# A change to a kernel

A Trainium2 kernel in raw Bass. Each change is traced through the code before it is run; then its result is given, and at the end why.

## The inputs

From the reference program:

~~~python
D_MODEL = 1024
BATCH = 1
SEQ = 512
DEPTH = 1
N_HEADS = 8
HEAD_DIM = 64
ATT_WIDTH = N_HEADS * HEAD_DIM
PATTERNS = ((128, 1), (512, 4), (2048, 16))
SSM_GROUPS = 16
SSM_GROUP_CH = 16
SSM_WIDTH = SSM_GROUPS * SSM_GROUP_CH
SSM_STATE = 64
D_FF = 2048
CONV_W = 3
IN_WIDTH = 3 * ATT_WIDTH + SSM_WIDTH + 2 * D_MODEL
EPS = 1e-6
NEG_INF = -1e30
DEPTH_2 = 2
MIX_WIDTH = D_MODEL
ATTN_HEADS = 8
ATTN_HEAD_DIM = 64
ATTN_DIM = ATTN_HEADS * ATTN_HEAD_DIM
CONV_DIM = D_MODEL // 4
CONV_WIDTH = 3
POOL_WINDOWS = (2, 4, 8, 16)
N_POOL_GROUPS = len(POOL_WINDOWS)
POOL_DIM = D_MODEL // 4
POOL_GD = POOL_DIM // N_POOL_GROUPS
D_FF_2 = 2816
Q_BLOCK = 128
RMS_EPS = 1e-6
SPLIT_SIZES = (ATTN_DIM, ATTN_DIM, ATTN_DIM, CONV_DIM, CONV_DIM, CONV_DIM, POOL_DIM)
IN_PROJ_WIDTH = sum(SPLIT_SIZES)
SPLIT_POINTS = tuple(int(v) for v in np.cumsum(SPLIT_SIZES)[:-1])
_drawn_inputs = setup_inputs
def setup_inputs(seed=0):
    out = dict(first_inputs(seed))
    for name, value in second_inputs(seed + 1).items():
        if name != "x":
            out[name + "_2"] = value
    return out
def setup_inputs(seed=0):
    import zlib
    import numpy as np
    out = dict(_drawn_inputs(seed))
    spreads = {}
    factors = {'g_mix': 8.0,
     'b_gate': 8.0,
     'a_re': 64.0,
     'a_im': 60.408,
     'log_dt': 64.0,
     'b_re': 64.0,
     'b_im': 64.0,
     'c_re': 64.0,
     'c_im': 64.0,
     'b_glu': 8.0,
     'g_ffn': 6.137,
     'b_conv': 8.0}
    for name, (base, spread) in spreads.items():
        noise = np.random.default_rng([zlib.crc32(name.encode()), seed]).standard_normal(out[name].shape)
        drawn = base * np.exp(spread * noise) if base else spread * noise
        out[name] = __import__('jax').numpy.asarray(drawn.astype(out[name].dtype))
    for name, factor in factors.items():
        out[name] = (out[name] * factor).astype(out[name].dtype)
    return out
~~~

## The kernel

This version passes the check below. Parts that the changes do not touch are left out, as marked.

~~~python
from contextlib import ExitStack
import concourse.bass as bass
from concourse import mybir
F32 = mybir.dt.float32
F32R = mybir.dt.float32r
BF16 = mybir.dt.bfloat16
ALU = mybir.AluOpType
ACT = mybir.ActivationFunctionType
P = 128
T = 512
D = 1024
DC = D // P
# ... lines 13 to 15 left out
TB = T // P
# ... lines 17 to 20 left out
STRIDE = 4
CHUNKS = T // STRIDE
HALF1 = 8
HALF2 = 11
RING = HALF2 * P
IN1, MERGE1, OUT1 = 0, 15, 19
FFN1 = 22
FFN1_HALF = HALF1 + DC // 2
LAYER0 = FFN1 + 2 * FFN1_HALF
FIRST_OF_NORM = 1
# ... lines 31 to 35 left out
COLS = {}
# ... lines 37 to 45 left out
TABS = {}
# ... lines 47 to 53 left out
CONV_STEPS = 2
# ... lines 55 to 60 left out
class Steps:
    def __init__(self, eng, sem):
        self.eng, self.sem, self.at, self.calls = eng, sem, 0, 0
    def __call__(self, ins):
        ins.then_inc(self.sem, 1)
        self.at = self.at + 1
        self.calls += 1
        self.eng.wait_ge(self.sem, self.at)
    def enter(self, i, per_turn):
        start = self.at
        self.at = i * per_turn + start
        return start
def program(nc, d):
    ctx = ExitStack()
    with ctx:
        def sb(name, shape, dt=F32):
            return ctx.enter_context(nc.sbuf_tensor(name, shape, dt))
        def sem(name):
            return ctx.enter_context(nc.semaphore(name))
# ... lines 80 to 84 left out
        u_lo = sb("u_lo", [P, DC, T], F32R)
# ... lines 86 to 94 left out
        mod = sb("mod", [P, 48])
        amp = sb("amp", [P, 16])
        c_act = sb("c_act", [P, 8])
# ... lines 98 to 107 left out
        def slot(n, k=1):
            return arena[:, n * T:(n + k) * T]
# ... lines 110 to 112 left out
        sq, x_acc, std, ux = slots(0, 2), slot(2), slot(3), slots(4, 2)
# ... lines 114 to 133 left out
        def in_h(name, at, shape):
            return nc.alloc_sbuf_tensor_at(name, [P] + shape, F32, offset=h_at + at * T * 4)
        C_grown = in_h("C_grown", 0, [2, SSM_TILES, STRIDE + 1, 32])
        K_small = in_h("K_small", 5, [SSM_TILES, P])
        ada_in_h = in_h("ada_in_h", 5, [3, 2 * D])
# ... lines 139 to 142 left out
        ada_late = in_h("ada_late", 17, [2 * D])
        ada_in_u = nc.alloc_sbuf_tensor_at("ada_in_u", [P, 4, 2 * D], F32, offset=u_at)
# ... lines 145 to 147 left out
        within = f_all[:, 6 * T:8 * T].rearrange("p (i n) -> p i n", i=SSM_TILES)
        B_turn = slot(12, 4).rearrange("p (r i n) -> p r i n", r=2, i=SSM_TILES)
        B_grown = slot(8, 4).rearrange("p (r i m c) -> p r i m c", r=2, i=SSM_TILES, m=STRIDE)
# ... lines 151 to 158 stand in the diff
        unit_bank, stat_bank, score, mix, out_bank = banks[0:2], banks[2], banks[3:5], banks[5:7], banks[7]
        z_bank = banks[3:7]
        consts_loaded = sem("consts_loaded")
        x_loaded = sem("x_loaded")
        cols_loaded, masks_loaded = sem("cols_loaded"), sem("masks_loaded")
        ada_loaded = [sem(f"ada_loaded{i}") for i in range(DC)]
# ... lines 165 to 174 left out
        lo_ready = sem("lo_ready")
        unit_done = sem("unit_done")
        taken = [sem(f"taken{i}") for i in range(2)]
# ... lines 178 to 183 stand in the diff
        sq_ready = sem("sq_ready")
        sq_used = sem("sq_used")
        fsq_ready = sem("fsq_ready")
# ... lines 187 to 212 left out
        sig_ready, ym_done, merged_ready, mhi_ready, m_ready = (
            sem(n) for n in ("sig_ready", "ym_done", "merged_ready", "mhi_ready", "m_ready"))
# ... lines 215 to 222 left out
        vec_step, act_step = sem("vec_step"), sem("act_step")
# ... lines 224 to 226 left out
        def col(name, i=0, n=1):
            return cols[:, bass.ds(COLS[name][0] + i, n)]
        def tab(name, a=0, b=None):
            at, n = TABS[name]
            return tabs[:, at + a:at + (n if b is None else b)]
# ... lines 232 to 237 left out
        def ffn2(l, s, half=0):
# ... lines 239 to 247 left out
        def _(sp_eng):
            e = sp_eng
            e.dma_start(cols[:], d["cols"]).then_inc(cols_loaded, 16)
            def load(p, s, src, n):
                if not isinstance(p, int) or p > 0:
                    e.wait_ge(lo_ready, 2 * p + s - 1)
                e.dma_start(raw[:, s, 0:n], src).then_inc(raw_loaded[s], 16)
            def load_pairs(p0, w, first, pairs):
                n = w.shape[2]
                with e.Fori(0, pairs) as i:
                    for s in range(2):
                        load(p0 + i, s, w[bass.ds(first + 2 * i + s, 1), :, :].rearrange("a p n -> p (a n)"), n)
            for k in range(DC):
                e.dma_start(ada_first[k], d["w_ada"][k]).then_inc(ada_loaded[k], 16)
# ... lines 262 to 265 left out
                if k == 5:
                    for s in range(2):
                        load(0, s, d["w_in"][s], D)
# ... lines 269 to 273 left out
            load_pairs(1, d["w_in"], 2, 1)
            for s in range(2):
                e.wait_ge(taken[s], 2)
            for m in range(STRIDE):
# ... lines 278 to 280 left out
                if m == 1:
                    load_pairs(2, d["w_in"], 4, 1)
            load_pairs(3, d["w_in"], 6, 2)
            e.wait_ge(k_taken, 2)
            for m in range(STRIDE):
                at = 32 * (STRIDE - 1 - m)
                e.dma_start(within[32 * m:32 * m + 32, :, at:P], K_small[0:32, :, 0:P - at]).then_inc(within_loaded, 16)
            load_pairs(5, d["w_in"], 10, MERGE1 - 5)
            e.wait_ge(y_taken, 2)
            for n in range(STRIDE):
# ... lines 291 to 311 stand in the diff
                        e.wait_ge(first_done, 2 * (q - 1) + s + 1)
                    else:
                        e.wait_ge(merged_ready, DC)
                    e.dma_start(first_raw[:, s, :], w[first + s]).then_inc(first_loaded[s], 16)
            def turn_heads(l, j):
# ... lines 317 to 320 left out
                        e.wait_ge(taken[h], mix2(l) + 2 * j + 2)
                for src, out in ((q_st, q_turned), (k_st, k_turned)):
                    for h in range(2):
# ... lines 324 to 331 stand in the diff
            for l in range(LAYERS):
                for s in range(2):
                    for half in range(2):
                        n, p0 = 2 * (2 * l + s) + half, ffn2(l, s, half)
                        skip = 1 - half
                        load_pairs(p0 + skip, d["w_gate_up"], 2 * HALF2 * n + 2 * skip, HALF2 - skip)
                        load_pairs(p0 + HALF2, d["w_down2"], DC * n, DC // 2)
# ... lines 339 to 342 left out
                    if s == 0:
                        for n in range(1, MIX2_IN):
                            for h in range(2):
                                load(mix2(l) + n, h, d["w_in2"][2 * MIX2_IN * l + 2 * n + h], D)
                                if h == 0 and n in (2, 4, 6, 8):
                                    turn_heads(l, n // 2 - 1)
                        load_pairs(mix2(l) + MIX2_IN, d["w_out2"], DC * l, 2)
                        e.wait_ge(cat_ready, 4 * l + 4)
                        load_first(FIRST_OF_NORM + 3 * l + 2, d["w_gate_up"], 4 * HALF2 * (2 * l + 1))
                        load_pairs(mix2(l) + MIX2_IN + 2, d["w_out2"], DC * l + 4, DC // 2 - 2)
# ... lines 353 to 361 left out
        def _(e):
# ... lines 363 to 373 left out
            for l in range(LAYERS):
                for s in range(2):
                    for half in range(2):
                        p0, skip = ffn2(l, s, half), 1 - half
# ... lines 378 to 385 left out
        def _(e):
            def unit(p, s, hi, lo, ks, bank=None, first=0, before=None, signal=True, free=1):
                bank = unit_bank[s] if bank is None else bank
# ... lines 389 to 441 left out
            def norm(r):
# ... lines 443 to 448 left out
                token_sums(out_bank, 1, f_sq, 2).then_inc(sums_ready, 1)
# ... lines 450 to 485 left out
            def mixer2(l):
# ... lines 487 to 498 left out
                def head_pair(j):
                    J = HEAD_PAIRS * l + j
# ... lines 501 to 552 left out
                for m in range(2):
                    e.wait_ge(pool_in, 2 * l + m + 1)
                    e.matmul(score[m][:], pool_w[:, m, :], pooled[:, m, :], start=True, stop=True).then_inc(pool_done, 1)
# ... lines 556 to 559 left out
                        e.wait_ge(cat_ready, 4 * l + c - HEAD_PAIRS + 1)
                with e.Fori(0, DC // 2) as i:
                    unit(pm + MIX2_IN + i, 0, from_h, from_h_lo, EIGHT,
# ... lines 563 to 582 stand in the diff
                        e.wait_ge(x_added, c + 1)
# ... lines 584 to 590 stand in the diff
                for m in range(4):
                    t = 4 * n + m
                    mm = e.transpose(bank[:, m * P:(m + 1) * P],
                                     B_grown[:, t // SSM_TILES, t % SSM_TILES, :, :].rearrange("p m c -> p (m c)"),
                                     tab("ident"))
# ... lines 596 to 598 left out
            def inputs():
                e.wait_ge(B_ready, 4)
                e.wait_ge(us_chunked, 16 * 4 * STRIDE)
                for n, bank in enumerate((*score, *mix)):
                    for m in range(4):
                        i = 4 * (n % 2) + m
                        mm = e.matmul(bank[:, m * P:(m + 1) * P], B_turn[:, n // 2, i, :], us_chunk[:, i, :],
                                      start=True, stop=True)
                    mm.then_inc(bu_done, 1)
            def within_stride(n):
# ... lines 609 to 611 left out
                for m in range(4):
                    for part in range(2):
                        mm = e.matmul(stat_bank[0:32, m * P:(m + 1) * P], B_grown[:, part, 4 * n + m, 0, :],
# ... lines 615 to 617 left out
            def outputs(n):
# ... lines 619 to 622 left out
                for m in range(4):
                    i, at = 4 * n + m, m * P
# ... lines 625 to 658 left out
            for j in range(HEAD_PAIRS):
# ... lines 660 to 670 left out
                for n, (p, s) in enumerate(((1, 1), (2, 0), (2, 1), (3, 0))):
# ... lines 672 to 686 left out
            for m in range(2):
                for k in range(2):
                    mm = e.matmul(score[m][:], tab("w_glu", 256 * k + P * m, 256 * k + P * m + P),
                                  gelu_y[:, k, :], start=k == 0, stop=k == 1)
                mm.then_inc(glu_done, 1)
# ... lines 692 to 716 stand in the diff
            e.wait_ge(sq_ready, DC)
            token_sums(out_bank, 1, sq[:, 1, :], 2).then_inc(x1_sums, 1)
            keep_warm(4)
            e.wait_ge(x1_inverse, 1)
            for b in range(TB):
                mm = e.matmul(stat_bank[:, b * P:(b + 1) * P], inv_f[:, b:b + 1].broadcast_to([P, P]), tab("ident"),
# ... lines 723 to 727 left out
            for c in EIGHT:
                e.wait_ge(u1_full, c + 1)
                for s in range(2):
                    mm = e.matmul(score[s][:], first_raw[:, s, c * P:(c + 1) * P], u1[:, c, :], start=c == 0,
# ... lines 732 to 734 left out
            for half in range(2):
                p0 = FFN1 + half * FFN1_HALF
                if half == 0:
                    unit(p0 + 1, 0, from_u, from_u_lo, EIGHT, before=lambda c: e.wait_ge(u_ready, DC + c + 1))
                    in_unit(p0 + 1, 1)
# ... lines 740 to 745 stand in the diff
                for s_ffn in range(2):
                    k_norm = 2 * s_ffn
                    for half in range(2):
# ... lines 749 to 752 left out
                        with e.Fori(2 - 2 * half, HALF2) as i:
# ... lines 754 to 760 left out
        def _(e):
# ... lines 762 to 764 left out
            def refill(p, s, n=D):
# ... lines 766 to 768 left out
                e.activation(w_hi[:, s, 0:n], raw[:, s, 0:n], ACT.Copy).then_inc(hi_ready, 1)
            def square(q, c):
                if c >= 2:
                    e.wait_ge(sq_used, 1 + DC * q + c - 1)
                e.activation(sq[:, c % 2, :], x[:, c, :], ACT.Square).then_inc(sq_ready, 1)
            def token_root(out, src):
                e.activation(out, src, ACT.Sqrt, bias=eps[:], scale=1.0 / D).then_inc(root_ready, 1)
# ... lines 776 to 782 left out
            def norm(r, p, part, g):
# ... lines 784 to 798 left out
                for c in range(DC):
                    e.wait_ge(x_ready, DC * r + c + 1)
                    e.activation(u_all[:, c, :], x[:, c, :], ACT.Identity,
                                 scale=col("norm_g", 2 * r * DC + c)).then_inc(u_full, 1)
                    e.wait_ge(u_full, DC * r + c + 1)
                    e.activation(u_hi[:, c, :], u_all[:, c, :], ACT.Copy).then_inc(uhi_ready, 1)
# ... lines 805 to 810 left out
                e.activation(rstd[:], mix[1][:], ACT.Copy).then_inc(rstd_ready, 1)
            def post_gain(r):
                table, at = (cols, COLS["norm_g"][0]) if r % 3 == 2 else (half_g, 0)
                return lambda c: table[:, bass.ds(at + (2 * r - 1) * DC + c, 1)]
            def root():
                e.activation(std, stat_bank[:], ACT.Sqrt, bias=eps[:], scale=1.0 / D).then_inc(std_ready, 1)
            def shifted(n, shift):
                e.wait_ge(mod_ready, n + 1)
                for c in range(DC):
                    e.wait_ge(ux_ready, DC * n + c + 1)
                    e.activation(u_hi[:, c, :], ux[:, c % 2, :], ACT.Identity,
                                 bias=mod[:, shift + c:shift + c + 1]).then_inc(uhi_ready, 1)
            e.wait_ge(cols_loaded, 16)
            e.activation(c_act[:], col("c", 0, 8), ACT.Silu).then_inc(cact_ready, 1)
            e.activation(co[:, 0, :], col("log_dt", 0, 8), ACT.Exp).then_inc(ssm_act, 1)
            e.wait_ge(ssm_vec, 1)
            e.activation(co[:, 3, :], co[:, 1, :], ACT.Exp)
            e.activation(co[:, 7, :], co[:, 5, :], ACT.Sin)
            e.activation(co[:, 8, :], co[:, 6, :], ACT.Sin).then_inc(ssm_act, 1)
            e.wait_ge(x_loaded, 16)
# ... lines 831 to 844 stand in the diff
                e.activation(slot(12 + n), bank[:], ACT.Copy).then_inc(B_ready, 1)
            for s in range(2):
                refill(IN1 + 1, s)
                e.activation(us[:, s, :].rearrange("p (s k) -> p s k", s=STRIDE),
                             unit_bank[s].rearrange("p (k s) -> p s k", s=STRIDE), ACT.Copy).then_inc(taken[s], 1)
            def stage_q():
                e.activation(q_st, unit_bank[0][:], ACT.Copy, scale=-ATT_SCALE).then_inc(taken[0], 1)
            refill(in_pair(0, 1), 0)
            stage_q()
            def gate(s, g):
                settled()
                e.activation(gates[:, bass.ds(g, 1), :].rearrange("p a t -> p (a t)"), unit_bank[s][:],
                             ACT.Identity, bias=col("b_gate", g)).then_inc(taken[s], 1)
            def take_out(j):
                e.wait_ge(pv_done, j + 1)
                e.activation(h_hi[:, 7 + j, :], out_bank[:], ACT.Copy).then_inc(ohi_ready, 1)
            def heads(j):
# ... lines 862 to 875 left out
                e.activation(k_st, unit_bank[1][:], ACT.Copy).then_inc(taken[1], 1)
                if j:
                    take_out(j - 1)
                else:
                    for n, bank in enumerate((*score, *mix)):
                        e.wait_ge(bu_done, n + 1)
                        e.activation(f[:, n, :], bank[:], ACT.Copy).then_inc(bu_ready, 1)
                refill(in_pair(j, 2), 0)
                e.activation(vT_st, unit_bank[0][:], ACT.Copy).then_inc(taken[0], 1)
                for n, (p, s) in enumerate(((2, 1), (3, 0), (3, 1), (4, 0))):
# ... lines 886 to 894 left out
                    if j == 0 and n < 2:
                        e.wait_ge(k_done, n + 1)
                        e.activation(K_small[0:32, 4 * n:4 * n + 4, :].rearrange("p i n -> p (i n)"),
                                     stat_bank[0:32, :], ACT.Copy).then_inc(k_taken, 1)
                    if last and n in (1, 2):
                        e.wait_ge(y_done, n)
                        e.activation(y_chunk[:, 4 * n - 4:4 * n, :].rearrange("p i k -> p (i k)"), stat_bank[:],
                                     ACT.Copy).then_inc(y_taken, 1)
# ... lines 903 to 910 left out
            refill(MERGE1, 0, 6 * P)
            gate(0, 3 * HEAD_PAIRS + 2)
            for m in range(2):
                e.wait_ge(glu_done, m + 1)
                e.activation(glu_s[:, m, :], score[m][:], ACT.Sigmoid, bias=col("b_glu", m)).then_inc(glu_ready, 1)
            for m in range(2):
                e.wait_ge(yy_ready, m + 1)
                e.activation(h_hi[:, 5 + m, :].rearrange("p (k s) -> p k s", s=STRIDE),
                             ssm_y[:, m, :].rearrange("p (s k) -> p k s", s=STRIDE), ACT.Copy).then_inc(yhi_ready, 1)
            refill(MERGE1, 1, 6 * P)
            gate(1, 3 * HEAD_PAIRS + 3)
            by_branch = gates.rearrange("p (g c) t -> p g c t", g=2)
            def merge(i, n):
                for s in range(2):
                    g = by_branch[:, :, bass.ds(2 * i + s, 1), :].rearrange("p g a t -> p g (a t)")
                    settled()
                    e.activation(g, g, ACT.Sigmoid).then_inc(sig_ready, 1)
                for s in range(2):
                    refill(MERGE1 + i + 1, s, n)
# ... lines 930 to 940 stand in the diff
                        refill(p0 + c // 2 + 1, c % 2)
# ... lines 942 to 948 stand in the diff
            squares_along(0, OUT1, DC - 1)
            e.wait_ge(x1_summed, 1)
            e.activation(root_f, f_sum, ACT.Sqrt, bias=eps[:], scale=1.0 / D).then_inc(x1_root, 1)
            e.wait_ge(mod_ready, 2)
            for c in range(DC):
                e.wait_ge(ux_ready, DC + c + 1)
                e.activation(u1[:, c, :], ux[:, c % 2, :], ACT.Identity,
                             bias=mod[:, 24 + c:25 + c]).then_inc(u1_full, 1)
                e.wait_ge(u1_full, c + 1)
                e.activation(u_hi[:, c, :], u1[:, c, :], ACT.Copy).then_inc(uhi_ready, 1)
                if c == 1:
                    refill(FFN1 + 1, 1)
            e.preload_act_table_set("silu_and_others")
            for half in range(2):
                p0 = FFN1 + half * FFN1_HALF
                def hidden1(i, first=False):
                    banks = score if first else unit_bank
                    if not first:
                        refill(p0 + i + 1, 0)
                    if first:
                        e.wait_ge(first_done, 1)
                    else:
                        e.wait_ge(unit_done, 2 * (p0 + i) + 1)
                    e.wait_ge(prep_ready, 2)
                    e.activation(a_pad[:, 2:T + 2], banks[0][:], ACT.Copy).then_inc(first_taken if first else taken[0], 1)
                    e.wait_ge(conv_ready, HALF1 * half + i + 1)
                    e.activation(ffn_s, ffn_u, ACT.Silu).then_inc(silu_ready, 1)
                    if first:
                        e.wait_ge(first_taken, 2)
                    else:
                        refill(p0 + i + 1, 1)
                        e.wait_ge(taken[1], p0 + i + 2)
                        settled()
                    e.activation(h_hi[:, bass.ds(i, 1), :].rearrange("p a t -> p (a t)"), ffn_h,
                                 ACT.Copy).then_inc(hhi_ready, 1)
# ... lines 984 to 993 left out
            for l in range(LAYERS):
                for s_ffn in range(2):
                    e.preload_act_table_set("silu_and_others")
                    r = 3 * l + 2 * s_ffn + 1
                    for half in range(2):
                        p0 = ffn2(l, s_ffn, half)
                        h0 = 16 + 44 * l + 22 * s_ffn + HALF2 * half
                        def hidden(i, n, ahead=True):
# ... lines 1002 to 1011 left out
                            e.activation(h_hi[:, bass.ds(i, 1), :].rearrange("p a t -> p (a t)"), ffn_h,
                                         ACT.Copy).then_inc(hhi_ready, 1)
# ... lines 1014 to 1032 left out
                    for j in range(HEAD_PAIRS):
                        J = HEAD_PAIRS * l + j
                        def sizes(h):
                            at = 16 * J + 2 * TB * h
# ... lines 1037 to 1041 left out
                        def logs(h):
                            at = 16 * J + 2 * TB * h
                            for n in range(TB):
                                az = softp[:, TB - 1 - n, 0:(n + 1) * P]
                                e.wait_ge(act_step, at + n + 1)
                                e.activation(az, az, ACT.Exp, scale=-1.0).then_inc(act_step, 1)
                            for n in range(TB):
                                az = softp[:, TB - 1 - n, 0:(n + 1) * P]
                                e.wait_ge(act_step, at + TB + n + 1)
# ... lines 1051 to 1072 left out
                        e.activation(h_hi[:, j, :], out_bank[:], ACT.Copy).then_inc(ohi2_ready, 1)
                    for m in range(2):
                        e.wait_ge(conv2_ready, 2 * l + m + 1)
                        e.activation(h_hi[:, 4 + m, :], cx[:, 2 + m, :], ACT.Copy).then_inc(chi_ready, 1)
                    for m in range(2):
                        e.wait_ge(pool_done, 2 * l + m + 1)
                        settled()
                        e.activation(h_hi[:, 6 + m, :], score[m][:], ACT.Identity,
                                     scale=col("pool_scale", 2 * l + m)).then_inc(phi_ready, 1)
# ... lines 1082 to 1085 left out
        def _(e):
# ... lines 1087 to 1092 left out
            def flat(ap):
                return ap.rearrange("p a t -> p (a t)")
# ... lines 1095 to 1170 left out
            def grow(out, n, re, im, conj):
# ... lines 1172 to 1175 left out
                p1, p2 = (arena[:, at * T:at * T + 128 * n].rearrange("p (i m c) -> p i m c", i=SSM_TILES, m=n)
                          for at in (21, 23))
# ... lines 1178 to 1188 left out
            grow(B_grown, STRIDE, b_bar[:, 0, :, :], b_bar[:, 1, :, :], False)
            e.sem_inc(B_padded, 1)
            e.wait_ge(masks_loaded, 16)
# ... lines 1192 to 1206 stand in the diff
                for c in range(DC):
                    if c >= 2:
                        e.wait_ge(u_ready, DC * n + c - 1)
# ... lines 1210 to 1214 left out
            def shift_lo(n, c, shift):
                e.wait_ge(uhi_ready, DC * n + c + 1)
                e.scalar_tensor_tensor(u_lo[:, c, :], ux[:, c % 2, :], mod[:, shift + c:shift + c + 1],
# ... lines 1218 to 1273 left out
            def split_out(j):
                e.wait_ge(ohi_ready, j + 1)
                e.tensor_tensor(h_lo[:, j, :], out_bank[:], as32(h_hi[:, 7 + j, :]), ALU.subtract).then_inc(o_taken, 1)
            def heads(j):
# ... lines 1278 to 1291 left out
                def take_probs(n):
# ... lines 1293 to 1296 left out
                    e.tensor_copy(pT(h, b).rearrange("p i t -> p (i t)"), mix[h][:, 0:(b + 1) * P]).then_inc(
# ... lines 1298 to 1306 left out
                e.tensor_copy(v_nat.rearrange("p i d -> p (i d)"), out_bank[:]).then_inc(v_ready, 1)
# ... lines 1308 to 1323 left out
            for m in range(2):
                e.scalar_tensor_tensor(ssm_y[:, m, :], us[:, m, :], col("d_skip", m), y_raw[:, m, :], ALU.mult,
# ... lines 1326 to 1337 left out
            for i in range(DC // 2):
                for s in range(2):
                    p, c = MERGE1 + i, 2 * i + s
                    g_att = flat(gates[:, bass.ds(c, 1), :])
# ... lines 1342 to 1372 stand in the diff
            e.tensor_reduce(f_sum, out_bank[:, 0:2 * TB].rearrange("p (b n) -> p b n", n=2),
                            mybir.AxisListType.X, ALU.add).then_inc(x1_summed, 1)
            e.wait_ge(x1_root, 1)
            e.reciprocal(inv_f, root_f).then_inc(x1_inverse, 1)
            e.wait_ge(x1_spread, 1)
            for c in range(DC):
                if c >= 2:
                    e.wait_ge(u1_full, c - 1)
                e.scalar_tensor_tensor(ux[:, c % 2, :], x[:, c, :], amp[:, 8 + c:9 + c], stat_bank[:], ALU.mult,
                                       ALU.mult).then_inc(ux_ready, 1)
            for c in range(DC):
                e.wait_ge(uhi_ready, DC + c + 1)
                e.tensor_tensor(u_lo[:, c, :], u1[:, c, :], as32(u_hi[:, c, :]), ALU.subtract).then_inc(u_ready, 1)
            step(e.memset(a_pad[:, 0:2], 0.0))
            e.sem_inc(prep_ready, 1)
            for half in range(2):
                p0 = FFN1 + half * FFN1_HALF
                def hidden1(i, first=False):
                    c = HALF1 * half + i
                    if first:
                        e.wait_ge(first_taken, 1)
                    else:
                        e.wait_ge(taken[0], p0 + i + 2)
                        settled()
                    step(e.tensor_scalar(ffn_u, a_pad[:, 2:T + 2], col("w_conv", c), col("b_conv", c),
                                         ALU.mult, ALU.add))
                    step(e.scalar_tensor_tensor(ffn_u, a_pad[:, 1:T + 1], col("w_conv", 16 + c), ffn_u,
                                                ALU.mult, ALU.add))
                    e.scalar_tensor_tensor(ffn_u, a_pad[:, 0:T], col("w_conv", 32 + c), ffn_u,
                                           ALU.mult, ALU.add).then_inc(conv_ready, 1)
                    e.wait_ge(silu_ready, c + 1)
                    if first:
                        e.wait_ge(first_done, 2)
                        e.tensor_tensor(ffn_h, score[1][:], ffn_s, ALU.mult).then_inc(first_taken, 1)
                    else:
                        e.wait_ge(unit_done, 2 * (p0 + i) + 2)
                        e.tensor_tensor(ffn_h, unit_bank[1][:], ffn_s, ALU.mult).then_inc(taken[1], 1)
                    e.wait_ge(hhi_ready, c + 1)
                    e.tensor_tensor(flat(h_lo[:, bass.ds(i, 1), :]), ffn_h, as32(flat(h_hi[:, bass.ds(i, 1), :])),
# ... lines 1412 to 1424 stand in the diff
                if ahead:
                    e.memset(gf_acc, 0.0)
                if crossed:
                    e.memset(cross_acc, 0.0)
                start, calls = step.at, step.calls
                def row(ap, c):
                    return flat(ap[:, bass.ds(c, 1), :])
# ... lines 1432 to 1434 left out
                def add_cross(p, s, c):
                    e.wait_ge(taken[s], p + 2)
                    settled()
                    step(e.scalar_tensor_tensor(cross, row(x, c), g(c), row(f, c), ALU.mult, ALU.mult))
# ... lines 1439 to 1500 left out
            def take_new(p, s, c):
                settled()
                e.tensor_copy(flat(f[:, bass.ds(c, 1), :]), unit_bank[s][:]).then_inc(taken[s], 1)
# ... lines 1504 to 1506 left out
            def post_gain(r):
                table, at = (cols, COLS["norm_g"][0]) if r % 3 == 2 else (half_g, 0)
# ... lines 1509 to 1520 left out
            for l in range(LAYERS):
# ... lines 1522 to 1526 left out
                for s_ffn in range(2):
                    r = 3 * l + 2 * s_ffn + 1
                    for half in range(2):
                        p0 = ffn2(l, s_ffn, half)
                        h0 = 16 + 44 * l + 22 * s_ffn + HALF2 * half
                        def hidden(i, first=False):
                            p, banks = p0 + i, score if first else unit_bank
                            done, at = (first_done, 2 * (FIRST_OF_NORM + r - 1)) if first else (unit_done, 2 * p)
                            e.wait_ge(done, at + 1)
                            g = e.tensor_tensor(ffn_g, banks[0][:], rstd[:], ALU.mult)
                            g.then_inc(first_taken if first else taken[0], 1)
                            e.wait_ge(done, at + 2)
# ... lines 1539 to 1547 left out
                            e.tensor_tensor(flat(h_lo[:, bass.ds(i, 1), :]), ffn_h,
                                            as32(flat(h_hi[:, bass.ds(i, 1), :])), ALU.subtract).then_inc(h_ready, 1)
# ... lines 1550 to 1596 left out
                    def split_out(j):
                        e.wait_ge(ohi2_ready, HEAD_PAIRS * l + j + 1)
                        e.tensor_tensor(h_lo[:, j, :], out_bank[:], as32(h_hi[:, j, :]), ALU.subtract).then_inc(o2_taken, 1)
                    def head_pair(j):
                        J = HEAD_PAIRS * l + j
# ... lines 1602 to 1640 left out
                        e.tensor_copy(v_nat.rearrange("p i d -> p (i d)"), out_bank[:]).then_inc(v2_ready, 1)
# ... lines 1642 to 1661 left out
                    e.tensor_tensor(k_st, score[1][:], rstd[:], ALU.mult).then_inc(first_taken, 1)
# ... lines 1663 to 1683 left out
def _layout(a):
# ... lines 1685 to 1691 left out
    row, colm = np.arange(P)[:, None], np.arange(P)[None, :]
# ... lines 1693 to 1730 left out
    out["w_merge"] = np.concatenate([_tiles(lead["w_proj_ssm"]), _tiles(lead["w_proj_att"])], axis=2)
    out["w_out"] = _tiles(lead["w_out"])
    up = _tiles(lead["w_up"]).reshape(2, 16, P, D)
# ... lines 1734 to 1763 left out
~~~

## The check

Each version is built for the chip and then run in the instruction-level simulator with its race detector on. The run must end, and the outputs must be finite and agree with the reference within bounds. A version can fail by a data race, a semaphore race, a deadlock, NaN or inf, wrong values, a read of memory that it has not written, or a refusal by the build. The simulator fills memory that was never written with NaN and refuses most reads of bytes that still belong to an earlier tile.

## Change 1, to the kernel above

~~~diff
--- before.py
+++ after.py
@@ -151,8 +151,10 @@
         b_bar = slot(25)[:, 0:2 * SSM_TILES * SSM_CH].rearrange("p (r i c) -> p r i c", r=2, i=SSM_TILES)
         ada_in_f = f.rearrange("p (n c) t -> p n (c t)", c=4)
         ada_first = [ada_in_u[:, n, :] for n in range(4)] + [ada_in_h[:, n, :] for n in range(3)] + [slot(12, 4)]
-        ada_rest = [ada_in_f[:, 0, :], ada_in_f[:, 1, :], ada_late[:]]
-        ada_row = [slot(20), slot(21), slot(20)]
+        ada_gate = f.rearrange("p (n c) t -> p n (c t)", c=2)
+        ada_shift = [ada_late[:], ada_in_f[:, 0, :], ada_in_f[:, 1, :]]
+        ada_row = slot(20)
+        gate_sum, shift_sum, gate2_sum = slot(20, 2), slot(18, 4), slot(24, 2)
         x_sq = slots(0, 8)
         banks = [ctx.enter_context(nc.psum_tensor(n, [P, T], F32)) for n in
                  ("unit_bank0", "unit_bank1", "stat_bank", "score0", "score1", "mix0", "mix1", "out_bank")]
@@ -178,6 +180,7 @@
         cact_ready = sem("cact_ready")
         ada_used = sem("ada_used")
         row_ready, mod_turned = sem("row_ready"), sem("mod_turned")
+        ada_added = sem("ada_added")
         x_squared, x_added = sem("x_squared"), sem("x_added")
         mod_ready = sem("mod_ready")
         prep_ready = sem("prep_ready")
@@ -291,21 +294,29 @@
                 for q in range(4):
                     e.dma_start(by_step(y_raw[32 * q:32 * q + 32], n),
                                 head_of(y_chunk[32 * n:32 * n + 32], q)).then_inc(y_loaded, 16)
-            def load_ada(n):
-                if n >= 3:
-                    e.wait_ge(ada_used, DC + n - 2)
-                else:
+            def load_ada_gate(k, loaded):
+                if k >= 4:
+                    e.wait_ge(ada_added, loaded + 2 * (k - 3))
+                row = k if loaded == 0 else DC + 3 * k + 2
+                e.dma_start(ada_gate[:, k % 4, :], d["w_ada_rows"][row]).then_inc(ada_loaded[k], 16)
+            def load_ada_shift(k):
+                if k == 1 or k == 2:
+                    e.wait_ge(ada_added, 2 * DC)
+                if k >= 3:
+                    e.wait_ge(ada_added, 2 * DC + 4 * (k - 2))
+                for h in range(2):
+                    e.dma_start(ada_shift[k % 3][:, h * D:(h + 1) * D], d["w_ada_rows"][DC + 3 * k + h]).then_inc(
+                        ada_loaded[k], 16)
+            for c in range(DC):
+                load(MERGE1 + c // 2, c % 2, d["w_merge"][c], 6 * P)
+                if c == 0:
                     e.wait_ge(y_ready, 2)
-                k = n % DC
-                for h, a in enumerate((DC + 3 * k + 1, DC + 3 * k + 2) if n >= DC else (k, DC + 3 * k)):
-                    e.dma_start(ada_rest[n % 3][:, h * D:(h + 1) * D], d["w_ada_rows"][a]).then_inc(ada_loaded[k], 16)
-            for u in range(2 * DC):
-                w, p = (d["w_merge"], MERGE1) if u < DC else (d["w_out"], OUT1)
-                load(p + u % DC // 2, u % 2, w[u % DC], w.shape[2])
-                if u == 0:
-                    load_ada(0)
-                if u < 2 * DC - 1:
-                    load_ada(u + 1)
+                    load_ada_gate(0, 0)
+                if c < DC - 1:
+                    load_ada_gate(c + 1, 0)
+            for c in range(DC):
+                load(OUT1 + c // 2, c % 2, d["w_out"][c], D)
+                load_ada_shift(c)
             def load_first(q, w, first):
                 for s in range(2):
                     if q:
@@ -324,8 +335,17 @@
                         e.dma_start(out[HD * h:HD * h + HD, :], src[HD - HD * h:P - HD * h, :]).then_inc(qk_turned, 16)
             load_first(0, d["w_up"], 0)
             for half in range(2):
-                skip = 1 - half
-                load_pairs(FFN1 + half * FFN1_HALF + skip, d["w_up"], 2 * (HALF1 * half + skip), HALF1 - skip)
+                if half == 0:
+                    load_pairs(FFN1 + 1, d["w_up"], 2, 1)
+                    e.wait_ge(ada_added, 6 * DC)
+                    for k in range(4):
+                        load_ada_gate(k, 6 * DC)
+                    load_pairs(FFN1 + 2, d["w_up"], 4, 4)
+                    for k in range(4, DC):
+                        load_ada_gate(k, 6 * DC)
+                    load_pairs(FFN1 + 6, d["w_up"], 12, HALF1 - 6)
+                else:
+                    load_pairs(FFN1 + FFN1_HALF, d["w_up"], 2 * HALF1, HALF1)
                 load_pairs(FFN1 + half * FFN1_HALF + HALF1, d["w_down"], DC * half, DC // 2)
                 if half == 0:
                     load_first(FIRST_OF_NORM, d["w_gate_up"], 0)
@@ -563,20 +583,26 @@
                          before=cat_chunk)
                     unit(pm + MIX2_IN + i, 1, from_h, from_h_lo, EIGHT)
                 norm(3 * l + 2)
-            def ada_part(m, k, src, bank):
-                e.wait_ge(ada_loaded[k], 16 + 32 * m)
+            def ada_part(k, src, bank):
+                e.wait_ge(ada_loaded[k], 16)
                 for q in range(4):
                     mm = e.matmul(bank[32 * q:32 * q + 32, :], c_act[:, k:k + 1].broadcast_to([P, 32]),
                                   src[:, q * T:(q + 1) * T], start=k == 0, stop=k == DC - 1)
                 mm.then_inc(ada_used, 1)
-            def turn_ada(m, bank):
-                e.wait_ge(row_ready, m + 1)
+            def turn_ada(bank):
+                e.wait_ge(row_ready, 1)
                 for b in range(TB):
-                    mm = e.transpose(bank[:, b * P:(b + 1) * P], ada_row[m][:, b * P:(b + 1) * P], tab("ident"))
+                    mm = e.transpose(bank[:, b * P:(b + 1) * P], ada_row[:, b * P:(b + 1) * P], tab("ident"))
+                mm.then_inc(mod_turned, 1)
+            def reduce_ada(added, src, n):
+                e.wait_ge(ada_added, added)
+                for c in range(n):
+                    mm = e.matmul(out_bank[:, 16 + c:17 + c], src[:, c * P:(c + 1) * P], tab("ones", 0, 1), start=True,
+                                  stop=True)
                 mm.then_inc(mod_turned, 1)
             e.wait_ge(cact_ready, 1)
             for k in EIGHT:
-                ada_part(0, k, ada_first[k], out_bank)
+                ada_part(k, ada_first[k], out_bank)
                 if k in (2, 3):
                     e.wait_ge(masks_loaded, 16)
                     for c in (2 * k - 4, 2 * k - 3):
@@ -584,7 +610,7 @@
                         mm = e.matmul(stat_bank[:], tab("ones"), x_sq[:, 2 * c, :], start=c == 0, stop=c == 3)
                     if k == 3:
                         mm.then_inc(sq_used, 1)
-            turn_ada(0, score[0])
+            turn_ada(score[0])
             e.wait_ge(row_ready, 1)
             e.wait_ge(B_padded, 1)
             for n, bank in enumerate((score[1], mix[0], mix[1], out_bank)):
@@ -692,25 +718,18 @@
             in_unit(in_pair(HEAD_PAIRS, 1), 1)
             e.wait_ge(y_split, 2)
             e.wait_ge(o_taken, HEAD_PAIRS + 1)
-            def ada_rest_part(n):
-                ada_part(1 + n // DC, n % DC, ada_rest[n % 3], mix[n // DC])
             for c in EIGHT:
                 p, s = MERGE1 + c // 2, c % 2
                 unit(p, s, lambda k: h_hi[:, 5 + k, :], lambda k: h_lo[:, 4 + k, :], range(2),
                      bank=score[s], signal="first")
                 unit(p, s, lambda k: h_hi[:, 7 + k, :], lambda k: h_lo[:, k, :], range(4), first=2,
                      signal="last")
-                ada_rest_part(c)
             for c in EIGHT:
                 unit(OUT1 + c // 2, c % 2, from_u, from_u_lo, EIGHT,
                      before=(lambda k: e.wait_ge(m_ready, k + 1)) if c == 0 else None)
                 if c == 0:
-                    turn_ada(1, out_bank)
-                if c == 0:
-                    ada_rest_part(DC)
-                if c < DC - 1:
-                    ada_rest_part(DC + 1 + c)
-            turn_ada(2, mix[0])
+                    reduce_ada(2 * DC, gate_sum, DC)
+            reduce_ada(6 * DC, shift_sum, 2 * DC)
             e.wait_ge(sq_used, 1 + DC - 1)
             token_sums(out_bank, 0, x_acc, 2)
             keep_warm(3)
@@ -740,6 +759,8 @@
                 with e.Fori(2 - 2 * half, HALF1) as i:
                     in_unit(p0 + i, 0)
                     in_unit(p0 + i, 1)
+                if half == 0:
+                    reduce_ada(8 * DC, gate2_sum, DC)
                 down(p0 + HALF1, HALF1 * half, HALF1)
             norm(0)
             for l in range(LAYERS):
@@ -831,14 +852,14 @@
             e.wait_ge(prep_ready, 1)
             for c in range(DC):
                 e.activation(x_sq[:, c, :], x[:, c, :], ACT.Square).then_inc(x_squared, 1)
-            def take_row(m, bank):
-                e.wait_ge(ada_used, DC * (m + 1))
-                e.activation(ada_row[m], bank[:], ACT.Copy).then_inc(row_ready, 1)
+            def take_row():
+                e.wait_ge(ada_used, DC)
+                e.activation(ada_row, out_bank[:], ACT.Copy).then_inc(row_ready, 1)
             e.wait_ge(sq_used, 1)
             root()
             for s in range(2):
                 refill(0, s)
-            take_row(0, out_bank)
+            take_row()
             shifted(0, 0)
             for n, bank in enumerate((score[1], mix[0], mix[1], out_bank)):
                 e.wait_ge(B_turned, n + 1)
@@ -930,11 +951,10 @@
                     e.wait_ge(merged_ready, 2 * i + s + 1)
                     settled()
                     e.activation(u_hi[:, bass.ds(2 * i + s, 1), :].rearrange("p a t -> p (a t)"),
-                                 slot(22 + s), ACT.Copy).then_inc(mhi_ready, 1)
+                                 out_bank[:], ACT.Copy).then_inc(mhi_ready, 1)
             with e.Fori(0, DC // 2 - 1) as i:
                 merge(i, 6 * P)
             merge(DC // 2 - 1, D)
-            take_row(1, mix[0])
             def squares_along(q, p0, refills):
                 for c in range(DC):
                     if c < refills:
@@ -942,7 +962,6 @@
                     if c:
                         e.wait_ge(taken[(c - 1) % 2], p0 + (c - 1) // 2 + 2)
                         square(q, c - 1)
-                take_row(2, mix[1])
                 e.wait_ge(taken[1], p0 + DC // 2 + 1)
                 square(q, DC - 1)
             e.preload_act_table_set("sqrt_and_others")
@@ -1192,15 +1211,26 @@
             e.tensor_scalar(mask_b[:], tab("strict"), 1e30, -1e30, ALU.mult, ALU.add)
             def by_row(ap):
                 return ap.rearrange("p (q b) -> p q b", b=TB)
-            def take_mod(m, bank):
+            def add_ada(k, loaded, added, src, halves, total):
+                e.wait_ge(ada_loaded[k], loaded)
+                if k:
+                    e.wait_ge(ada_added, added + len(halves) * k)
+                for q, bank in enumerate(halves):
+                    w = src[:, q * T:(q + 1) * T]
+                    out = total[:, q * T:(q + 1) * T] if k == DC - 1 else bank[:]
+                    if k:
+                        e.scalar_tensor_tensor(out, w, c_act[:, k:k + 1], bank[:], ALU.mult, ALU.add).then_inc(ada_added, 1)
+                    else:
+                        e.tensor_scalar(out, w, c_act[:, 0:1], None, ALU.mult).then_inc(ada_added, 1)
+            def take_reduced(m, at, n):
                 e.wait_ge(mod_turned, m + 1)
-                step(e.tensor_tensor(by_row(mod[:, 16 * m:16 * m + 16]),
-                                     bank.rearrange("p (b q r) -> p q b r", b=TB, q=4)[:, :, :, 0],
-                                     by_row(col("b_ada", 16 * m, 16)), ALU.add))
+                step(e.tensor_tensor(mod[:, at:at + n], out_bank[:, 16:16 + n], col("b_ada", at, n), ALU.add))
             def amplify(n, g_name, scale):
                 step(e.scalar_tensor_tensor(amp[:, 8 * n:8 * n + 8], mod[:, scale:scale + 8], 1.0,
                                             col(g_name, 0, 8), ALU.add, ALU.mult))
-            take_mod(0, score[0])
+            e.wait_ge(mod_turned, 1)
+            step(e.tensor_tensor(by_row(mod[:, 0:16]), score[0].rearrange("p (b q r) -> p q b r", b=TB, q=4)[:, :, :, 0],
+                                 by_row(col("b_ada", 0, 16)), ALU.add))
             amplify(0, "g_mix", 8)
             e.sem_inc(mod_ready, 1)
             def modulate(n, shift):
@@ -1342,31 +1372,34 @@
                     g_ssm = flat(gates[:, bass.ds(c + DC, 1), :])
                     e.wait_ge(sig_ready, c + 1)
                     e.wait_ge(unit_done, 2 * p + s + 1)
-                    step(e.tensor_tensor(slot(24), score[s][:], g_ssm, ALU.mult))
+                    step(e.tensor_tensor(stat_bank[:], score[s][:], g_ssm, ALU.mult))
                     e.tensor_tensor(slot(25), unit_bank[s][:], g_att, ALU.mult).then_inc(taken[s], 1)
                     e.wait_ge(taken[s], p + 2)
-                    e.tensor_tensor(slot(22 + s), slot(24), slot(25), ALU.add).then_inc(merged_ready, 1)
+                    e.tensor_tensor(out_bank[:], stat_bank[:], slot(25), ALU.add).then_inc(merged_ready, 1)
+                    add_ada(c, 32, 0, ada_gate[:, c % 4, :], mix, gate_sum)
                     e.wait_ge(mhi_ready, c + 1)
-                    e.tensor_tensor(flat(u_lo[:, bass.ds(c, 1), :]), slot(22 + s),
+                    e.tensor_tensor(flat(u_lo[:, bass.ds(c, 1), :]), out_bank[:],
                                     as32(flat(u_hi[:, bass.ds(c, 1), :])), ALU.subtract).then_inc(m_ready, 1)
-            take_mod(1, out_bank)
+            take_reduced(1, 16, DC)
             def take_update(p, s, c, gate):
                 xc = flat(x[:, bass.ds(c, 1), :])
                 e.wait_ge(unit_done, 2 * p + s + 1)
                 e.scalar_tensor_tensor(xc, unit_bank[s][:], mod[:, bass.ds(gate + c, 1)], xc, ALU.mult,
                                        ALU.add).then_inc(taken[s], 1)
-            step(e.memset(x_acc, 0.0))
+            step(e.memset(stat_bank[:], 0.0))
             for k in range(DC):
+                add_ada(k, 64, 2 * DC, ada_shift[k % 3], (*score, *mix), shift_sum)
                 take_update(OUT1 + k // 2, k % 2, k, 16)
                 if k:
                     e.wait_ge(sq_ready, k)
-                    step(e.tensor_tensor(x_acc, x_acc, sq[:, (k - 1) % 2, :], ALU.add))
+                    step(e.tensor_tensor(x_acc if k == DC - 1 else stat_bank[:], stat_bank[:], sq[:, (k - 1) % 2, :],
+                                         ALU.add))
                     e.sem_inc(sq_used, 1)
             def gated_update(p0, gate):
                 with e.Fori(0, DC // 2) as i:
                     for s in range(2):
                         take_update(p0 + i, s, 2 * i + s, gate)
-            take_mod(2, mix[0])
+            take_reduced(2, 24, 2 * DC)
             amplify(1, "g_ffn", 32)
             e.sem_inc(mod_ready, 1)
             e.wait_ge(x1_sums, 1)
@@ -1412,13 +1445,18 @@
                                     ALU.subtract).then_inc(h_ready, 1)
                 if half == 0:
                     hidden1(0, True)
-                skip = 1 - half
-                with e.Fori(skip, HALF1) as i:
-                    start = step.enter(i - skip if skip else i, CONV_STEPS)
-                    hidden1(i)
-                step.at = start + (HALF1 - skip) * CONV_STEPS
                 if half == 0:
+                    for i in range(1, HALF1):
+                        add_ada(i - 1, 80, 6 * DC, ada_gate[:, (i - 1) % 4, :], mix, gate2_sum)
+                        hidden1(i)
+                    add_ada(DC - 1, 80, 6 * DC, ada_gate[:, 3, :], mix, gate2_sum)
+                    take_reduced(3, 40, DC)
                     gated_update(p0 + HALF1, 40)
+                else:
+                    with e.Fori(0, HALF1) as i:
+                        start = step.enter(i, CONV_STEPS)
+                        hidden1(i)
+                    step.at = start + HALF1 * CONV_STEPS
             def norm(r, p, take, part, g, update):
                 ahead, crossed, late = r < NORMS - 1, 0 < r < NORMS - 1, r % 3 == 2
                 e.memset(f_acc, 0.0)
~~~

### Trace

1. The hunks, in order.
- Buffers: `ada_gate` (f in four slots of 2T), `ada_shift` (`ada_late`, f[0:4T], f[4T:8T]), `gate_sum` = slots 20-21, `shift_sum` = 18-21, `gate2_sum` = 24-25.
- New semaphore `ada_added`.
- SP: `load_ada_gate` and `load_ada_shift` replace `load_ada`. Eight more gate loads go into FFN1 half 0.
- PE: only the first ada part stays. `reduce_ada` writes `out_bank[:, 16:16+n]` and is called three times.
- ACT: `take_row(1)` and `take_row(2)` go. The merge copy reads `out_bank`.
- DVE: `add_ada` accumulates in `mix`/`score`. The merge uses `stat_bank` and `out_bank`. Squares are summed in `stat_bank`. The half-0 loop is unrolled.

2. Counts of `ada_loaded[k]`. The first load gives 16, the gate load 32, two shift DMAs 64 and the second gate load 80. The waits are 32, 64 and 80. Could shift increments fill the gate wait? `load_ada_shift(0)` has no `ada_added` wait, but it follows `load(OUT1, 0)` and gate load 7, which waited for `ada_added >= 8`, so gate 0 was consumed. Shifts 1 and 2 wait for 16, and later ones wait longer. The second gate loads follow `wait_ge(ada_added, 6 * DC)`. Each wait has one set of increments.

3. Counts of `ada_added`. The gate phase gives 2 per k (16), the shift phase 4 per k (48) and gate2 2 per k (64). These match `reduce_ada(16)`, `(48)` and `(64)`.
- Gate load 4 waits 2·1 = 2, so k=0 is done with slot 0. Load 7 waits 8, so k=3 is done.
- Shift 3 waits 16+4 = 20 (k=0, `ada_late`). Shift 7 waits 36 (k=4, buffer 1).
- Gate2 load 4 waits 50.
- In `add_ada`, `added + len(halves) * k` orders each read of the bank after the previous trip's write.
- `mod_turned` runs 1, 2, 3, 4, and `take_reduced(m)` waits m+1.

All counts agree.

4. Values. The old columns 16:32 came from rows k and DC+3k, and 32:48 from DC+3k+1 and DC+3k+2. The new code has 16:24 from row k, 24:40 from DC+3k+{0,1} and 40:48 from DC+3k+2, which is the same map. The matmul `src[:, cP:(c+1)P].T @ ones` sums over partitions and puts column cP+j on partition j of `out_bank[:, 16+c]`. That is the layout `mod[:, gate + c]` uses. Every matmul is `start=True, stop=True`, so clearing bits loses no partial sum.

5. Operand legality. Each DVE instruction has at most one PSUM tensor input, as in `score[s]` with `g_ssm`, `stat_bank` with `slot(25)`, `w` with `bank`, and `out_bank` with `u_hi`. All PSUM writes are fp32. ACT may read PSUM. No refusal follows from the printed lines.

6. The merged value now lives in one bank instead of `slot(22 + s)`. Is it overwritten early?
- The DVE write for c+1 follows the `mhi_ready >= c+1` wait, so ACT's read of c is finished.
- DVE's own subtract read precedes the next trip's `step` on the `stat_bank` product, and the wait in that `step` covers the read before the write.
- `stat_bank` is written under `step`.
- ACT reads `out_bank` while `add_ada` works on `mix`, which are other banks.
- The subtract waits for `mhi_ready`, so ACT and DVE never share `out_bank`.

This holds.

7. `reduce_ada(2 * DC, gate_sum, DC)` writes `out_bank[:, 16:24]` on PE. The last reader is the c=7 subtract, which signals `m_ready` = 8. `ada_added >= 16` alone comes before that subtract. However, `unit(OUT1, 0, ..., before=lambda k: e.wait_ge(m_ready, k + 1))` runs first on PE and reaches 8 at k=7. That wait closes it.

8. Second reduce. PE writes `out_bank[:, 16:32]` after `ada_added >= 48`, and DVE's `take_reduced(1)` finished under `step` long before. PE then runs:
`reduce_ada(6 * DC, shift_sum, 2 * DC)`; `e.wait_ge(sq_used, 1 + DC - 1)`; `token_sums(out_bank, 0, x_acc, 2)`; `keep_warm(3)`; `wait_ge(sq_ready, DC)`; `token_sums(out_bank, 1, sq[:, 1, :], 2)`.
On DVE, trip k=7 adds into `x_acc`, does `e.sem_inc(sq_used, 1)` (value 1+7 = 8), and goes straight to `take_reduced(2, 24, 2 * DC)`. That waits for `mod_turned >= 3` and reads `out_bank[:, 16:32]` on all 128 partitions.

Does anything keep that read apart from `token_sums`? PE's release is `sq_used >= 8`, which is given before the read. DVE's release is `mod_turned >= 3`, which is given before `token_sums`. PE waits on nothing that follows `take_reduced(2)` until `x1_inverse`. DVE waits for `x1_sums` only after the read. `ada_added` reached 48 at the start of trip 7, so `mod_turned` is probably already 3, and `sq_used` = 8 starts both accesses together.

The old code read `mix[0]` here (`take_mod(2, mix[0])`), so the sharing is new. The body of `token_sums` is left out. Its bank is printed, and the later reduce reads `out_bank[:, 0:2 * TB]`, columns 0 to 7, so the bytes differ from 16:32. The Trainium skill, "PSUM — Partial Sum Buffer", states that a TensorE write and a VectorE read in the same bank and quadrant collide even on disjoint columns, and that guarding must be by bank, not by address. This is an unordered pair on `out_bank`.

9. Square sum. `memset(stat_bank)` is followed by k=1..6 accumulating in place and k=7 writing `x_acc`. PE's next write to `stat_bank` follows `x1_inverse`, which is after all of it. `score` and `mix` are free during OUT1: DVE read `score[s]` earlier under `step`, which waits for that read. `shift_sum` overlaps `gate_sum` at slots 20-21, and its write at k=7 follows `take_reduced(1)`, which waited for PE's read.

10. FFN1 half 0, checked for deadlock.
- DVE `add_ada(0)` before `hidden1(1)` needs gate2 load 0, which is issued after pair FFN1+1 and has only `ada_added >= 48` in front.
- Loads 4 to 7 follow pair FFN1+5, which needs `lo_ready` of pair FFN1+4. They also need `ada_added` 50 to 56, reached before `hidden1(4)`.
- DVE first needs load 4 before `hidden1(5)`.

The GpSimd lines that raise `lo_ready` are left out, and the printed lines show no cycle. Whether `ffn_*` or `a_pad` alias f or slots 24-25 is also left out. `reduce_ada(8 * DC)` follows DVE's `f_sum` read through `ada_added >= 64`, and `take_reduced(3)` comes before `gated_update`.

11. Weighing. Counts, layout and operands hold, and steps 6, 7 and 9 close on quoted lines. The one open fault is step 8: the DVE read of `out_bank[:, 16:32]` and both PE `token_sums` writes to the same bank have no semaphore between them on any schedule. The columns are disjoint, so the values would probably be right if only bytes were compared, which leaves some room for a pass. The forecast is a PSUM bank conflict, reported as a data race.

Verdict before the run: it fails with a data race (chance of passing: 27 in 100).

### Result

The version failed with a data race.

~~~text
PsumBankConflict: PSUM bank conflict (core 0): DVE READ(out_bank) and the earlier PE WRITE(out_bank) both use PSUM bank 7, partitions 0-31, and nothing orders them: the earlier instruction is PE instruction #1414 and engine DVE is only synchronized with PE instructions through #1404.
Prior Instruction I-3295 :  PE Matmult out=[dt.float32@out_bank_set+5:[[512, 128], [1, 1]]] in=[dt.float32@tabs_set+256:[[2304, 128], [1, 1]], dt.float32@arena_set+768:[[13312, 128], [1, 128]]] start_tensor_calc=True stop_tensor_calc=True tile_size=(128, 128) tile_position=(0, 0) 
Current Instruction I-10952 : DVE TensorTensor wait:S[mod_turned]>=3 out=[dt.float32@mod_set+24:[[48, 128], [1, 16]]] in=[dt.float32@out_bank_set+16:[[512, 128], [1, 16]], dt.float32@cols_set+32:[[854, 128], [1, 16]]] op=AluOpType.add  update:S[vec_step]++1
~~~

## Trying a fix

Step 8 found this: the DVE read waiting for `mod_turned` >= 3 meets PE #1414, writing `out_bank` column 5, while DVE knows PE only through #1404. PE needs a wait on `mod_ready` >= 2 before both `token_sums`; DVE raises it after that read.

~~~diff
--- before.py
+++ after.py
@@ -732,4 +732,5 @@
             reduce_ada(6 * DC, shift_sum, 2 * DC)
             e.wait_ge(sq_used, 1 + DC - 1)
+            e.wait_ge(mod_ready, 2)
             token_sums(out_bank, 0, x_acc, 2)
             keep_warm(3)
~~~

The second `mod_ready` increment follows `take_reduced(2, 24, 2 * DC)` under `step`, so both `token_sums` start after the read. No cycle arises: `reduce_ada(6 * DC, shift_sum, 2 * DC)` gives `mod_turned` its third count before the new PE wait, and DVE needs `x1_sums` only after raising `mod_ready`. No count changes. The remaining risk is a hidden fault in FFN1 half 0, where the left-out aliases of f, slots 24-25 and `mix` matter. Chance of passing: 77 in 100.

The patched version passed the check.

The run confirms that with `e.wait_ge(mod_ready, 2)` the ordering fault is gone and no further one shows in the simulator; the patched version was not run on a chip. The patch cures the fault and keeps the whole change. It also orders both `token_sums` and `keep_warm(3)` after `amplify(1, "g_ffn", 32)`, which the conflict does not need. A semaphore raised between `take_reduced(2, 24, 2 * DC)` and that line would order the read alone.

## Why change 1 failed

The rule that decides the case stands in the message and in the Trainium skill, "PSUM — Partial Sum Buffer": two engines must be ordered per bank and quadrant, not per address. Before the change the DVE read was `take_mod(2, mix[0])`, in another bank than both `token_sums`.

By that page, an overlap on a chip raises `PSUM_COLLISION` and can corrupt the read (not run).

The trace in hindsight. The forecast before the first run was right. Step 8 decided it by applying the bank rule. The message settles step 11's doubt: for two engines in PSUM the checker compares bank and quadrant, not bytes. The reported write belongs to the second `token_sums`: its operand at `arena_set+768` lies in slot 1, which is `sq[:, 1, :]`, while `x_acc` is slot 2. Step 8's timing argument concerned the first. Step 7 rested on the left-out body of `unit`, step 8 on that of `token_sums`, and step 9's "PE's next write to `stat_bank`" on that of `keep_warm`. Step 10 rested on the left-out `lo_ready` lines and aliases. The patched version keeps those lines and passes, which settles these doubts for the simulator only.

To carry over. When a change moves a matmul result into spare columns of a PSUM bank that TensorE soon writes again, check that a semaphore orders the VectorE read against the following matmuls into that bank and quadrant. Disjoint columns in the same bank and quadrant do not keep them apart.
